# A change to a kernel

A Trainium2 kernel in raw Bass. Each change is traced through the code before it is run; then its result is given, and at the end why.

## The inputs

From the reference program:

~~~python
D_MODEL = 1024
BATCH = 1
SEQ = 1024
DEPTH = 1
CHUNK = 64
POOL_WIDTH = 1024
POOL_WINDOWS = (2, 4, 8, 16)
POOL_GROUPS = len(POOL_WINDOWS)
POOL_GROUP_WIDTH = POOL_WIDTH // POOL_GROUPS
HGRN_WIDTH = 1024
HGRN_EXPAND = 128
HGRN_HEADS = HGRN_WIDTH // HGRN_EXPAND
HGRN_HEAD_V = HGRN_WIDTH // HGRN_HEADS
MIX_WIDTH = POOL_WIDTH + HGRN_WIDTH
IN_WIDTH = 2 * POOL_WIDTH + 4 * HGRN_WIDTH
EPS = 1e-6
MIX_WIDTH_2 = D_MODEL
HEAD_DIM = 64
ATTN_WIDTH = MIX_WIDTH_2 // 2
ATTN_HEADS = ATTN_WIDTH // HEAD_DIM
SGU_WIDTH = MIX_WIDTH_2 - ATTN_WIDTH
SGU_GROUP_DIM = 64
SGU_GROUPS = SGU_WIDTH // SGU_GROUP_DIM
SGU_CHUNK = 128
DILATED_PATTERNS = ((128, 1), (512, 4), (2048, 16))
BLOCK_Q = 128
ROPE_THETA = 500000.0
ROT_DIM = HEAD_DIM // 4
ROT_HALF = ROT_DIM // 2
D_FF = ((8 * D_MODEL // 3 + 255) // 256) * 256
IN_PROJ_WIDTH = 3 * ATTN_WIDTH + 2 * SGU_WIDTH
RMS_EPS = 1e-6
LN_EPS = 1e-5
_drawn_inputs = setup_inputs
def setup_inputs(seed=0):
    out = dict(first_inputs(seed))
    for name, value in second_inputs(seed + 1).items():
        if name != "x":
            out[name + "_2"] = value
    return out
def setup_inputs(seed=0):
    import zlib
    import numpy as np
    out = dict(_drawn_inputs(seed))
    spreads = {}
    factors = {'ada_b': 3.178,
     'pool_scale': 12.975,
     'hgrn_norm_w': 10.055,
     'sgu_ln_gain_2': 6.401,
     'sgu_ln_bias_2': 35.819}
    for name, (base, spread) in spreads.items():
        noise = np.random.default_rng([zlib.crc32(name.encode()), seed]).standard_normal(out[name].shape)
        drawn = base * np.exp(spread * noise) if base else spread * noise
        out[name] = __import__('jax').numpy.asarray(drawn.astype(out[name].dtype))
    for name, factor in factors.items():
        out[name] = (out[name] * factor).astype(out[name].dtype)
    return out
~~~

## The kernel

This version passes the check below. Parts that the changes do not touch are left out, as marked.

~~~python
import math
from contextlib import ExitStack
import numpy as np
import concourse.bass as bass
import concourse.mybir as mybir
F32 = mybir.dt.float32
F32R = mybir.dt.float32r
I32 = mybir.dt.int32
ACT = mybir.ActivationFunctionType
ALU = mybir.AluOpType
AX = mybir.AxisListType
P = 128
# ... lines 13 to 16 left out
HALF = 512
# ... lines 18 to 61 left out
OUT = {name: a + 1 for a, name in enumerate(("U2", "U3", "C22", "U4", "C21", "C11", "C12"))}
# ... lines 63 to 65 left out
BANK_OF = {name: b for b, name in enumerate(FIRST_PRODUCTS)}
# ... lines 67 to 70 left out
D_OP = {name: a for a, name in enumerate(DOWN)}
# ... lines 72 to 108 left out
Q_POS = {n: a for a, n in enumerate(Q_ORDER_A)}
# ... lines 110 to 121 left out
def down_steps():
    return [(n, DOWN[n // DJ], n % DJ) for n in range(DN)]
TASKS = 11
SPAN_TASK = [4, 5, 7, 8, 9]
SPAN_BANK = [6, 7, 6, 7, 6]
TASK_BASE, TASK_U, TASK_O, TASK_MS = 3, 6, 10, 11
C_U, C_G, C_Q, C_F, C_V, C_GH = 0, 8, 16, 24, 32, 40
IN2_BLOCKS = [0, 4, 1, 2, 3]
IN2_SLOTS = [0, 2, 3, 1]
B_IQ, B_IK, B_IV, B_IU, B_IVS = [IN2_BLOCKS.index(_b) for _b in range(5)]
N_SGU, N_SGU_SQ, N_SGU_NORM = 8, 17, 28
T_ORDER = [4, 5, 6, 7, 0, 1, 2, 3]
PAIRS = [T_ORDER[2 * _r:2 * _r + 2] for _r in range(NT // 2)]
M_NORM, M_LN, M_SGU, M_ATT = (0, 1), 8, 9, 10
M_RES = [2, 11, 17]
T_BASE = [0, 2 * KT, 4 * KT, 5 * KT, 6 * KT]
T_END = 8 * KT
X_BANKS = 7
KEEP_WARM = 44
ACC_OPS = KT + 1
CHUNK_BUFS = 4
GATE_PARTS = 2 * KT + 2
def x_turn(half, k):
    return KT * (1 - half) + k
T_SLOTS = {2: [2, 3, 1]}
Q_ORDER = [4, 5, 6, 7, 0, 1, 2, 3]
Q_SLOT = {4: 0, 5: 1, 6: 0, 7: 1, 0: 0, 1: 1, 2: 0, 3: 1}
def program(nc, ap):
    ctx = ExitStack()
    with ctx:
        def sb(name, shape, dt=F32):
            return ctx.enter_context(nc.sbuf_tensor(name, shape, dt))
        def sem(name):
            return ctx.enter_context(nc.semaphore(name))
        h_hi = sb("h_hi", [P, KT, S], F32R)
        h_hi_at = nc.sbuf_base - KT * S * 4
        h_lo = sb("h_lo", [P, KT, S], F32R)
        h_lo_at = nc.sbuf_base - KT * S * 4
        w_raw = sb("w_raw", [P, RAW, 1024])
        w_raw_at = nc.sbuf_base - RAW * 1024 * 4
        w_hi = sb("w_hi", [P, 2, 1024], F32R)
        w_hi_at = nc.sbuf_base - 2 * 1024 * 4
        w_lo = sb("w_lo", [P, 2, 1024], F32R)
        w_lo_at = nc.sbuf_base - 2 * 1024 * 4
# ... lines 166 to 172 stand in the diff
        psum = ctx.enter_context(nc.psum_tensor("psum", [P, 8, HALF], F32))
        def rounded_pages(name, i, n):
            return nc.alloc_sbuf_tensor_at(name, [P, n * PAGE], F32R, offset=arena_at + i * PAGE * 4)
        t4_hi, t3_lo, t3_hi, t1_lo, t4_lo, t1_hi = [
            rounded_pages(name, i, 2).rearrange("p (k c) -> p k c", c=HALF)
            for name, i in (("t4_hi", 0), ("t3_lo", 4), ("t3_hi", 6), ("t1_lo", 8), ("t4_lo", 10), ("t1_hi", 12))]
        gw_more = rounded_pages("gw_more", 20, 3).rearrange("p (q e c) -> p q e c", e=2, c=HALF)
        def page(i, n=1):
            return arena[:, i * PAGE:(i + n) * PAGE]
        def tiles(i, n=NT):
            return page(i, n).rearrange("p (t c) -> p t c", c=PAGE)
        def two_banks(slot):
            return psum[:, 2 * slot:2 * slot + 2, :].rearrange("p b n -> p (b n)")
        def half_bank(n, half):
            return 0 if n == 1 and half == 0 else 4
        def col(name, i=0, n=1):
            return cols[:, VROW[name] + i:VROW[name] + i + n]
        silu_c = st[:, 0:8]
        c_col = silu_c
        mod = st[:, 8:24]
        mul_a = st[:, 24:32]
        lb = st[:, 32:40]
        one_lb = st[:, 40:48]
        lb_tmp = st[:, 48:56]
        ss = st[:, 56:72]
        ms = st[:, 72:80]
        rstd = st[:, 80:88]
        end_decay = st[:, 88:96]
        mean = st[:, 96:104]
        neg_max = st[:, 104:112]
        r_den = st[:, 112:120]
        pos = st[:, 120:128]
        sums = st[:, 128:136]
        ms_half0 = st[:, 136:144]
        ms_pair = [st[:, 144 + 4 * i:148 + 4 * i] for i in range(2)]
        rstd_pair = [st[:, 152 + 4 * i:156 + 4 * i] for i in range(2)]
        den_ = page(26)[:, 0:AH * NT]
        X0 = 0
        ADA = 8
        ACC = 26
        GATE_W = 25
        VECS, SQUARES = 20, 21
        WHOLE = [20, 21]
        FIRST_W = 22
        FIRST_RAW = 18
        GATE_ROW = 26
        NPOST = 25
        MIX = 0
        B_SIG, B_K, B_B, B_Q, B_QE, B_VT, B_V, B_KDT, B_KD, B_ATT = range(16, 26)
        B_SQ = 7
        B_S, B_D, B_K4, B_Q4 = 2, (3, 4, 5), 6, 1
        U_PAGES = [(16, 21), (17, 18)]
        S_A, S_B = 22, 24
        PW = [23, 19]
        RC = 20
        chunk_w = lambda c: page(ADA + 2 * (c % CHUNK_BUFS), 2).rearrange("p (k c) -> p k c", c=2 * P)
        chunk_acc = lambda c, e: page(ACC)[:, 2 * P * (2 * (c % 2) + e):2 * P * (2 * (c % 2) + e + 1)]
        first_ = rounded_pages("first_", FIRST_W, 4).rearrange("p (u e c) -> p u e c", e=2, c=PAGE)
# ... lines 231 to 236 stand in the diff
        mixp = [page(MIX + i) for i in range(16)]
        Y = tiles(16)
        XR = tiles(0)
        XO = tiles(8)
        o_c = {"C11": Y[:, 0:4, 0:HALF], "C12": Y[:, 0:4, HALF:], "C21": Y[:, 4:8, 0:HALF], "C22": Y[:, 4:8, HALF:]}
        o_raw = {"A11": [page(8 + j)[:, 0:HALF] for j in range(OJ)], "A21": [page(8 + j)[:, HALF:] for j in range(OJ)],
                 "A12": [page(j)[:, 0:HALF] for j in range(OJ)], "A22": [page(j)[:, HALF:] for j in range(OJ)]}
        spare = nc.alloc_sbuf_tensor_at("spare", [P, KT * S], F32, offset=h_hi_at).rearrange("p (k c) -> p k c", c=S)
        spare_lo = nc.alloc_sbuf_tensor_at("spare_lo", [P, KT * S], F32, offset=h_lo_at).rearrange("p (k c) -> p k c", c=S)
        o_raw["S3"] = [spare[:, j, 0:HALF] for j in range(OJ)]
        ob = {"B11": spare[:, :, HALF:], "B12": spare_lo[:, :, HALF:], "B22": spare_lo[:, :, 0:HALF], "B21": spare[:, :, 0:HALF]}
        ob.update({"T2": ob["B11"], "T4": ob["B11"], "T3": ob["B12"], "T1": ob["B12"]})
        O_A = {"P1": "A11", "P7": "S3", "P6": "A11", "P5": "A21", "P4": "A22", "P3": "A22", "P2": "A12"}
        oa_ring = nc.alloc_sbuf_tensor_at("oa_ring", [P, RAW * 1024], F32R, offset=w_raw_at).rearrange("p (s e c) -> p s e c", e=2, c=HALF)
        oa_last = rounded_pages("oa_last", 0, 8).rearrange("p (i e h c) -> p i e h c", e=2, h=2, c=HALF)
        def out_a(n):
            return [oa_ring[:, n % 4, e, :] if n < ON - 4 else oa_last[:, n % 4, e, 1, :] for e in range(2)]
        quarter = lambda x: x.rearrange("p a (b c) -> p (a b) c", c=HALF)
        q_tile = {"B11": quarter(w_raw[:, 0:2, :]), "B12": quarter(w_raw[:, 2:4, :]), "T2": page(0, 2).rearrange("p (j c) -> p j c", c=HALF), "T1": page(2, 2).rearrange("p (j c) -> p j c", c=HALF)}
        for name, at in (("B22", w_hi_at), ("B21", w_lo_at)):
            q_tile[name] = nc.alloc_sbuf_tensor_at("q_" + name, [P, 2048], F32, offset=at).rearrange("p (j c) -> p j c", c=HALF)
        Q_TILE = {"P1": "B11", "P7": "B12", "P6": "T2", "P5": "T1", "P4": "B11", "P3": "B22", "P2": "B21"}
        q_raw = {"A11": spare[:, 4:8, 0:HALF], "A21": spare[:, 4:8, HALF:], "A12": spare[:, 0:4, 0:HALF], "A22": spare[:, 0:4, HALF:],
                 "S3": page(20, 2).rearrange("p (j c) -> p j c", c=HALF)}
        qa_ring = rounded_pages("qa_ring", 8, 4).rearrange("p (s e c) -> p s e c", e=2, c=HALF)
        q_first = rounded_pages("q_first", 4, 4).rearrange("p (s e c) -> p s e c", e=2, c=HALF)
        qa_last = rounded_pages("qa_last", 12, 2).rearrange("p (s e c) -> p s e c", e=2, c=HALF)
        def q_a(n):
            if n in (24, 25):
                return [h_hi[:, 2 * n - 44 + e, HALF:] for e in range(2)]
            x = q_first[:, n] if n < QJ else qa_ring[:, n % 4] if n < QN - 2 else qa_last[:, n - (QN - 2)]
            return [x[:, e, :] for e in range(2)]
        def q_b2(n):
            return [h_lo[:, n % 8, e * HALF:(e + 1) * HALF] for e in range(2)]
        def in2_first(j, kk):
            if j < 2:
                return [x[:, j, kk * HALF:(kk + 1) * HALF] for x in (w_hi, w_lo)]
            return [oa_last[:, 2 * (j - 2) + kk, e, 0, :] for e in range(2)]
        def out_b(n):
            return [x[:, n % 4 // 2, n % 2 * HALF:(n % 2 + 1) * HALF] for x in (w_hi, w_lo)]
        vs_b, u_b, v_b, q_b, k_b = [page(4 * i, 4).rearrange("p (t c) -> p t c", c=ATT) for i in range(5)]
        SPAT, SPAT_T = 20, 21
        ROPE = page(22)
        ROPE_T = [page(23)[:, 0:512], page(23)[:, 512:1024], page(26)[:, 0:512]]
# ... lines 281 to 288 left out
        c11, c12, c21, c22 = [
            nc.alloc_sbuf_tensor_at(name, [P, 2 * PAGE], F32, offset=at + i * PAGE * 4).rearrange("p (t c) -> p t c", c=HALF)
# ... lines 291 to 299 left out
        as_raw = {name: halves(24, 2)[:, a, :] for a, name in enumerate(("S1", "S2", "S3", "S4"))}
# ... lines 301 to 314 left out
        x_lo["B12"] = nc.alloc_sbuf_tensor_at("b12_lo", [P, 2 * PAGE], F32R, offset=w_raw_at).rearrange("p (k c) -> p k c", c=HALF)
        r12 = page(6, 2).rearrange("p (k c) -> p k c", c=HALF)
        plain_a21 = rounded_pages("plain_a21", 26, 1)
        plain_w = {"A11": w_slot("S2"), "A12": w_slot("S1"), "A22": w_slot("A22"), "A21": [plain_a21[:, 0:HALF], plain_a21[:, HALF:]]}
        s_raw = {name: page(14 + a // 2)[:, (a % 2) * HALF:(a % 2 + 1) * HALF] for a, name in enumerate(("S1", "S2", "S3", "S4"))}
# ... lines 320 to 351 left out
        sq_done, ln_done, rs_done, o1_done, o_done = (sem("sq_done"), sem("ln_done"), sem("rs_done"),
# ... lines 353 to 407 left out
        def _(sp):
# ... lines 409 to 425 left out
            for s, c in enumerate((C_F, C_GH, C_V, C_Q)):
# ... lines 427 to 429 left out
            for s, c in enumerate((C_F, C_GH, C_V, C_Q)):
# ... lines 431 to 478 left out
            for i, g in enumerate(G_ORDER):
# ... lines 480 to 512 left out
            for b, blk in enumerate(IN2_BLOCKS):
# ... lines 514 to 636 left out
        def _(pool):
            unit_scale = ones[:].rearrange("p (a n) -> p a n", a=1).to_broadcast([P, KT, P])
            def split(u, s, landed, after, by_act=0):
# ... lines 640 to 642 left out
                if after is not None:
# ... lines 644 to 715 left out
            for a, s in enumerate(IN2_SLOTS):
# ... lines 717 to 778 left out
            for a, name in enumerate(("A11", "A21", "A12", "A22")):
# ... lines 780 to 811 left out
            def pair_lo(i, par):
                for q, name in enumerate(PRODUCTS):
# ... lines 814 to 824 left out
        def _(pe):
# ... lines 826 to 848 left out
            def transposes(n, src, order=range(KT), ready=None):
                ring = T_SLOTS[n]
                for a, k in enumerate(order):
                    if ready is not None and ready[a]:
# ... lines 853 to 855 left out
                    for t in range(NT):
                        o = two_banks(ring[a % len(ring)])[:, t * P:(t + 1) * P]
# ... lines 858 to 862 left out
            def transpose_half(n, half, ks, src=None):
                for k in ks:
# ... lines 865 to 867 left out
                    for a in range(4):
                        t = 4 * half + a
                        mm = pe.transpose(psum[:, half_bank(n, half) + k % 4, a * P:(a + 1) * P], (Y if src is None else src)[:, t, k * P:(k + 1) * P], ident[:])
# ... lines 871 to 892 left out
            def chunk_sums(c):
                pe.wait_ge(ada_acc, ACC_OPS * (c + 1))
                pe.wait_ge(mod_done, max(2 * c, 1))
                for a in range(2):
                    mm = pe.matmul(acc_mm[:, 2 * c + a:2 * c + a + 1], chunk_acc(c, 0)[:, a * P:(a + 1) * P], ones[:, 0:1], start=True, stop=True)
# ... lines 898 to 908 left out
            for _ in range(KEEP_WARM):
                pe.matmul(psum[:, X_BANKS, 0:P], ones[:], ones[:], start=True, stop=True)
# ... lines 911 to 924 left out
            def task_t0(h):
                pe.wait_ge(vt_done, h + 1)
                if not (type(h) is int and h == 0):
                    pe.wait_ge(ln_done, h)
                for i in range(NT):
                    mm = pe.transpose(blocks128(two_banks(2), i), blocks128(page(B_VT), i), ident[:])
                mm.then_inc(task_full, 1)
            def task_t1(h):
                pe.wait_ge(kdec_done, h + 1)
                if not (type(h) is int and h == 0):
                    pe.wait_ge(o1_done, h)
                for i in range(NT):
                    mm = pe.transpose(blocks128(two_banks(3), i), blocks128(page(B_KDT), i), ident[:])
                mm.then_inc(task_full, 1)
            def task_base(h):
                pe.wait_ge(v_done, h + 1)
                pe.wait_ge(kq4_done, 2 * h + 2)
                for i in range(NT):
                    mm = pe.matmul(blocks128(two_banks(2), i), blocks128(page(B_K4), i), blocks128(page(B_Q4), i), start=True, stop=True)
                mm.then_inc(task_full, 1)
            def task_span(h, j):
                if j < 2:
                    pe.wait_ge(kd_done, h + 1)
                else:
                    pe.wait_ge(pick_done, NL * h + (j - 1))
                pe.wait_ge(lvl_done, NL * h + j + 1)
                w = SPANS[j]
                for i in range(NT):
                    kq = blocks128(page(B_D[j % 3]), i)
                    late = kq.rearrange("p (n u w) -> p n u w", u=2, w=w)[:, :, 1, :]
                    rows = 64 if w == 64 else P
                    o = psum[0:rows, SPAN_BANK[j], 64 * i:64 * (i + 1)].rearrange("p (n w) -> p n w", w=w)
                    mm = pe.matmul(o, kq[:, 0:rows], late, start=True, stop=True)
                mm.then_inc(task_full, 1)
            def task_u(h):
                pe.wait_ge(base_done, h + 1)
                pe.wait_ge(kd_done, h + 1)
                for i in range(NT - 1):
                    mm = pe.matmul(blocks128(two_banks(2), i), blocks128(KD, i), blocks128(V, i), start=True, stop=True)
                mm.then_inc(task_full, 1)
            def task_o(h):
                pe.wait_ge(pick_done, NL * h + NL)
                pe.wait_ge(s_done, (NT - 1) * h + NT - 1)
                pe.wait_ge(qe_done, h + 1)
                for i in range(NT):
                    mm = pe.matmul(blocks128(two_banks(3), i), blocks128(V, i), blocks128(ATTN, i), start=True, stop=(i == 0))
                    if i:
# ... lines 972 to 980 stand in the diff
                z(0, 0)
                if not first:
                    task_o(h - 1)
                z(0, 1)
                if not first:
                    task_ms(h - 1)
                z(1, 0)
                task_t0(h)
                task_t1(h)
                z(1, 1)
                task_base(h)
                task_span(h, 0)
                z(2, 0)
                task_span(h, 1)
                task_u(h)
                z(2, 1)
                task_span(h, 2)
                z(3, 0)
                task_span(h, 3)
                z(3, 1)
                task_span(h, 4)
            for i in range(2 * KT - X_BANKS, 2 * KT):
                pe.wait_ge(*xt_taken(i))
            for k in range(KT):
                if k + 1 < KT:
                    chunk_sums(k + 1)
                if k < KT - 1:
                    pe.wait_ge(first_ready, 2 * k + 2)
                else:
                    ready(3)
                pe.wait_ge(hi_done, 2 * k + 2)
                pe.wait_ge(lo_done, 2 * k + 2)
                for u in range(3):
                    for half in range(2):
                        mm = first_k(u, half, k)
                    if k == KT - 1:
                        mm.then_inc(w_used, 1)
                first_k(3, 0, k)
            pe.wait_ge(mod_done, 2 * KT + 1)
            for k in range(KT):
                mm = first_k(3, 1, k)
            mm.then_inc(w_used, 1)
            def gate_rows():
                pe.wait_ge(gate_acc, GATE_PARTS)
                pe.wait_ge(pmix_done, 4)
                for n in range(2):
                    mm = pe.matmul(psum[:, 6 + n, :], ones[:], page(ACC)[:, n * HALF:(n + 1) * HALF], start=True, stop=True)
                mm.then_inc(mod_mm, 1)
            def z_half(it, j, half):
                if half == 0:
                    if type(it) is int and j == 1:
# ... lines 1032 to 1034 left out
                mm = fm_half(j % 2, two_banks(j % 2), half)
# ... lines 1036 to 1045 left out
            def pool_unit(g, j):
                pool_slot(g, j)
                z_unit(U_POOL + 4 * g + j, j, two_banks(j % 2))
# ... lines 1049 to 1066 left out
            def pool_half(j, half):
# ... lines 1068 to 1070 left out
                mm = fm_half(j % 2, two_banks(j % 2), half)
# ... lines 1072 to 1134 left out
            for a, j in enumerate(IN2_SLOTS):
# ... lines 1136 to 1141 left out
            def tm_block(u, js, on_last, free, order=range(NT)):
                for j in js:
                    pe.wait_ge(w_ready, u + (j + 1))
                    for kk in range(2):
                        k = 2 * j + kk
                        for a, t in enumerate(order):
                            if k == 0 and free is not None:
# ... lines 1149 to 1157 left out
            for g in range(SGU_G):
                mm = pe.transpose(blocks128(two_banks(0), g), blocks128(page(SPAT), g), ident[:])
# ... lines 1160 to 1164 left out
            def qk_pair(m):
# ... lines 1166 to 1169 left out
                for c0 in range(0, w, HALF):
                    c1 = min(c0 + HALF, w)
                    o = [two_banks(e)[:, c0:c1] for e in range(2)]
# ... lines 1173 to 1182 left out
            def p_t(n):
# ... lines 1184 to 1186 left out
                for j in range(n // AH + 1):
                    mm = pe.transpose(blocks128(two_banks(2), j), blocks128(probs[n % 4], j), ident[:])
                mm.then_inc(pt_full, 1)
            def pv(n):
# ... lines 1191 to 1194 left out
                for j in range(i + 1):
                    mm = pe.matmul(two_banks(3)[:, h * P:(h + 1) * P], blocks128(probs_t[n % 2], j),
                                   v_b[:, j, (h // 2) * P:(h // 2 + 1) * P], start=(j == 0), stop=(j == i))
                mm.then_inc(pv_full, 1)
            def q_transpose(k):
                for t in range(NT):
                    mm = pe.transpose(blocks128(two_banks(Q_SLOT[k]), t), (att_o, u_b)[k // 4][:, t, (k % 4) * P:(k % 4 + 1) * P], ident[:])
# ... lines 1202 to 1338 left out
            for q, name in enumerate(SECOND_PRODUCTS):
# ... lines 1340 to 1356 left out
            def gu_pair(i):
                for q, name in enumerate(PRODUCTS):
# ... lines 1359 to 1399 left out
        def _(act):
# ... lines 1401 to 1418 left out
            A(lb_tmp, ones[:, 0:8], ACT.Sqrt)
# ... lines 1420 to 1422 left out
            def take_hi(n, mul=None, order=range(KT)):
                for a, k in enumerate(order):
                    act.wait_ge(tr_full, T_BASE[n] + a + 1)
                    src = two_banks(T_SLOTS[n][a % len(T_SLOTS[n])])
                    if mul is None:
# ... lines 1428 to 1435 left out
            def x_square(i, t):
# ... lines 1437 to 1439 left out
                A(page(SQUARES), tiles(X0)[:, t, :], ACT.Square, accum_out=ss[:, t:t + 1]).then_inc(ss_done, 2)
# ... lines 1441 to 1452 left out
            for i, t in enumerate((4, 5)):
                x_square(i, t)
            x_root(1)
            for i, t in enumerate((0, 1)):
# ... lines 1457 to 1472 left out
                act.wait_ge(mod_done, 2 * k + 3)
                for half in (1, 0):
                    act.wait_ge(*xt_taken(x_turn(half, k)))
                A(h_hi[:, k, :], spare_lo[:, k, :], ACT.Identity, scale=mul_a[:, k:k + 1], bias=mod[:, k:k + 1]).then_inc(hi_done, 1)
                if k >= 2:
                    act.wait_ge(lo_done, 2 * k - 2)
                A(page(WHOLE[k % 2]), spare_lo[:, k, :], ACT.Identity, scale=mul_a[:, k:k + 1], bias=mod[:, k:k + 1]).then_inc(hi_done, 1)
                if k + 2 == KT // 2:
                    act.wait_ge(lnrow_in, 64)
                if k + 2 < KT:
                    first_round(k + 2)
            act.wait_ge(lb_step, 1)
            A(lb_tmp, lb_tmp, ACT.Exp).then_inc(silu_done, 1)
            bB, qe, vt = page(B_B), page(B_QE), page(B_VT)
            def span_exp(h, j):
                act.wait_ge(d_done, NL * h + j + 1)
                A(page(B_D[j % 3]), page(B_D[j % 3]), ACT.Exp).then_inc(e_done, 1)
            def base_exp(h):
                act.wait_ge(d4_done, h + 1)
                A(page(B_K4), page(B_Q4), ACT.Exp, scale=-1.0).then_inc(e4_done, 1)
                A(page(B_Q4), page(B_Q4), ACT.Exp).then_inc(e4_done, 1)
            def front(it, z0):
                act.wait_ge(w_used, z0 + 1)
                if not (type(it) is int and it == 0):
                    act.wait_ge(fc_done, it)
                A(page(B_SIG), two_banks(0), ACT.Sigmoid).then_inc(sig_done, 1)
            def gate_sig(it):
                act.wait_ge(w_used, 4 * it + 2)
                A(mix_slot(it), two_banks(1), ACT.Sigmoid).then_inc(gsig_done, 1)
            def log_f(it):
                act.wait_ge(fc_done, it + 1)
                A(bB, bB, ACT.Ln).then_inc(lf_done, 1)
            def decays(it):
                act.wait_ge(b_done, it + 1)
                A(end_decay, bB.rearrange("p (c t) -> p c t", t=P)[:, :, P - 1], ACT.Exp).then_inc(end_done, 1)
                act.wait_ge(dk_done, it + 1)
                A(page(B_KDT), page(B_KDT), ACT.Exp).then_inc(ek_done, 1)
            def take_q(it, z0, slot=1):
                act.wait_ge(w_used, z0 + 4)
                if not (type(it) is int and it == 0):
                    act.wait_ge(lvl_done, NL * it)
                copy(page(B_Q), two_banks(slot)).then_inc(q_done, 1)
            def take_v(it, z0, slot=0):
                act.wait_ge(w_used, z0 + 3)
# ... lines 1517 to 1526 stand in the diff
                act.wait_ge(task_full, TASKS * h + 1)
                copy(page(B_V), two_banks(2)).then_inc(v_done, 1)
                act.wait_ge(task_full, TASKS * h + 2)
# ... lines 1530 to 1535 stand in the diff
                A(page(B_SQ), two_banks(2), ACT.Ln, scale=1.0 / P, bias=EPS).then_inc(ln_done, 1)
                act.wait_ge(ln_done, h + 1)
                A(page(B_SQ), page(B_SQ), ACT.Exp, scale=-0.5).then_inc(rs_done, 1)
            def mix_slot(it):
                return arena[:, bass.ds((MIX + 8 + it) * PAGE, PAGE)]
            front(0, 0)
            gate_sig(0)
            take_v(0, 0, 2)
            log_f(0)
            take_q(0, 0, 3)
            decays(0)
            def step(it):
                h = it - 1
                begin(h)
                front(it, 4 * it)
                if not (type(it) is int and it == 1):
                    o_norm(h - 1)
                take_vk(h)
                span_exp(h, 2)
                gate_sig(it)
                span_exp(h, 3)
                span_exp(h, 4)
                take_v(it, 4 * it)
                log_f(it)
                take_q(it, 4 * it)
                decays(it)
            step(1)
            with act.Fori(2, HEADS) as it:
                step(it)
            def pool_in(g, j):
                act.wait_ge(w_used, U_POOL + 4 * g + j + 1)
                if j % 2 == 0:
                    if g >= 2:
                        act.wait_ge(pm_full, 2 * (g - 2) + 2)
                    copy(page(U_PAGES[g % 2][j // 2]), two_banks(0)).then_inc(pu_done, 1)
                else:
                    A(mixp[2 * G_ORDER[g] + j // 2], two_banks(1), ACT.Sigmoid).then_inc(pgs_done, 1)
            h = HEADS - 1
            begin(h)
            act.wait_ge(fc_done, HEADS)
            pool_in(0, 0)
            o_norm(h - 1)
            take_vk(h)
            act.dma_start(page(PW[0]).rearrange("p (g c d) -> p g c d", g=2, c=2),
# ... lines 1580 to 1587 left out
            o_squares(h)
# ... lines 1589 to 1598 left out
            def take_p1(i, par):
                act.wait_ge(gp_done, NPR * i + 1)
                copy(p1_of[par], psum[:, BANK_OF["A11"], :]).then_inc(p1_done, 2 if type(i) is int and i == 1 else 1)
# ... lines 1602 to 1606 left out
            def out_hi(n, name, j):
# ... lines 1608 to 1612 left out
                if x is not None:
# ... lines 1614 to 1617 left out
            def out_square(name, t, i, col_, e=0):
# ... lines 1619 to 1621 left out
                A(page((24, 25)[e])[:, 0:HALF], o_c[name][:, t, :], ACT.Square, accum_out=ss[:, col_:col_ + 1]).then_inc(ysq_done, 1)
# ... lines 1623 to 1630 left out
            def out_x(pair, e=0):
                x = (XO, XR)[e]
                for a, t in enumerate(PAIRS[pair]):
                    act.wait_ge(res_done, NT * e + 2 * pair + a + 1)
                    act.wait_ge(ss_done, (NT, 32)[e] + 2 * pair + a)
                    A(page(25), x[:, t, :], ACT.Square, accum_out=ss[:, t:t + 1]).then_inc(ss_done, 1)
# ... lines 1637 to 1703 left out
            def gelu(b, dst, kw):
                for a, t in enumerate(T_ORDER):
# ... lines 1706 to 1712 left out
            for t in range(NT):
                if t:
                    act.wait_ge(var_done, 4 + t)
                A(JUNK3, vs_b[:, t, :], ACT.Square, bias=mean[:, t:t + 1], accum_out=ss[:, t:t + 1]).then_inc(var_done, 1)
# ... lines 1717 to 1719 left out
            copy(page(SPAT_T), two_banks(0)).then_inc(spat_tr, 1)
            take_hi(2)
            N = AH * NT
            def pt_copy(n):
# ... lines 1724 to 1727 left out
                copy(probs_t[n % 2][:, 0:w], two_banks(2)[:, 0:w]).then_inc(pt_done, 1)
            def mix_square(x, i, t, col_):
                act.wait_ge(ss_done, 16 + i)
                A(JUNK3, x[:, t, :], ACT.Square, accum_out=ss[:, col_:col_ + 1]).then_inc(ss_done, 1)
            def q_raw_copy(k):
                act.wait_ge(tr_full, T_BASE[3] + Q_ORDER.index(k) + 1)
                A(spare[:, k, :], two_banks(Q_SLOT[k]), ACT.Identity, scale=cols[:, VROW["attn_out_norm_2"] + k:VROW["attn_out_norm_2"] + k + 1]).then_inc(hi_done, 2)
            def q_hi_a(n, name, j):
# ... lines 1736 to 1740 left out
                if x is not None:
# ... lines 1742 to 1747 left out
            def q_hi_b(n, name, j):
# ... lines 1749 to 1751 left out
                if x is not None:
# ... lines 1753 to 1756 left out
            for n in range(N + 2):
# ... lines 1758 to 1777 left out
                if n == N - 1:
                    A(lb_tmp, ones[:, 0:8], ACT.Sqrt)
# ... lines 1780 to 1814 left out
            def q_x(t):
                i = T_ORDER.index(t)
                act.wait_ge(res_done, NT + i + 1)
                A(Y[:, t, :], XR[:, t, :], ACT.Square, accum_out=ss[:, t:t + 1]).then_inc(ss_done, 1)
                act.dma_start(x_mid[1][t], XR[:, t, :]).then_inc(spilled_a if i < 4 else spilled_b if t < 2 else spilled[1], 16)
            def q_square(t):
                act.wait_ge(o_sums, Q_C0 + Q_C11[t])
                act.wait_ge(ysq_done, 24 + 2 * t)
                A(page(25), Y[:, t, :], ACT.Square, accum_out=ss[:, NT + t:NT + t + 1]).then_inc(ysq_done, 2)
# ... lines 1824 to 1876 left out
            def b_taken(k):
                act.wait_ge(tr_full, T_BASE[4] + KT + 2 * k + 2)
                for e, name in enumerate(("B12", "B22")):
# ... lines 1880 to 1882 left out
            def t_hi(k):
                for a, (name, raw) in enumerate((("T1", r11), ("T3", r22), ("T2", t2_raw))):
# ... lines 1885 to 1931 left out
            def gu_pair(i, par, order, then, settled, ahead=False):
                for q, name in enumerate(order):
# ... lines 1934 to 1957 left out
            def square(y, t, col_, ready, i):
                act.wait_ge(sums_out, OUT0 + ready)
                act.wait_ge(ysq_done, 32 + i)
                A(h_lo[:, 7, 0:HALF], y[:, t, :], ACT.Square, accum_out=ss[:, col_:col_ + 1]).then_inc(ysq_done, 1)
# ... lines 1962 to 1964 left out
            for n in range(4, DN):
                round_a(n)
                round_b(n)
                if n == DJ:
                    A(lb_tmp, ones[:, 0:8], ACT.Sqrt)
# ... lines 1970 to 1985 left out
        def _(dve):
# ... lines 1987 to 1996 left out
            def take_lo(n, mul=None, order=range(KT)):
                for a, k in enumerate(order):
                    dve.wait_ge(hi_done, T_BASE[n] + a + 1)
                    src = two_banks(T_SLOTS[n][a % len(T_SLOTS[n])])
                    hi = h_hi[:, k, :].bitcast(F32)
                    if mul is None:
# ... lines 2003 to 2011 left out
            dve.memset(ones[:], 1.0).then_inc(ones_set, 1)
# ... lines 2013 to 2067 left out
            for i, t in enumerate((6, 7)):
# ... lines 2069 to 2073 left out
            for i, t in enumerate((2, 3)):
# ... lines 2075 to 2099 left out
            def gate_g(it):
                dve.wait_ge(gsig_done, it + 1)
                m = arena[:, bass.ds((MIX + 8 + it) * PAGE, PAGE)]
                TT(m, m, two_banks(1), ALU.mult).then_inc(g_done, 1)
# ... lines 2104 to 2111 left out
            def decay_sums(it):
                dve.wait_ge(lf_done, it + 1)
                for c in range(NT):
                    x = dve.tensor_tensor_scan(b_chunks[:, c, :], ones[:], b_chunks[:, c, :], 0.0, ALU.mult, ALU.add)
# ... lines 2116 to 2124 left out
            def span_d(h, j):
                w = SPANS[j]
                d, b4 = halves(page(B_D[j % 3]), w), halves(bb, w)
# ... lines 2128 to 2134 left out
                TT(page(B_K4)[:, 0:S // BASE], b4[:, :, 0], b4[:, :, BASE - 1], ALU.add).then_inc(d4_ref, 1)
                dve.wait_ge(d4_ref, h + 1)
                ref = page(B_K4)[:, 0:S // BASE].rearrange("p (n a) -> p n a", a=1).to_broadcast([P, S // BASE, BASE])
                STT(x.rearrange("p (n w) -> p n w", w=BASE), ref, -0.5, b4, ALU.mult, ALU.add).then_inc(d4_done, 1)
            def base_kq(h):
                dve.wait_ge(e4_done, 2 * h + 2)
                TT(page(B_K4), page(B_K4), kk_, ALU.mult).then_inc(kq4_done, 1)
                TT(page(B_Q4), page(B_Q4), qq, ALU.mult).then_inc(kq4_done, 1)
            def span_kq(h, j):
                w = SPANS[j]
                e, k4, q4 = halves(page(B_D[j % 3]), w), halves(kk_, w), halves(qq, w)
                dve.wait_ge(e_done, NL * h + j + 1)
                TT(e[:, :, 0, :], e[:, :, 0, :], k4[:, :, 0, :], ALU.mult)
                TT(e[:, :, 1, :], e[:, :, 1, :], q4[:, :, 1, :], ALU.mult).then_inc(lvl_done, 1)
            att3 = page(B_ATT).rearrange("p (i t) -> p i t", t=P)
            base_mask = lvl_mask[:, 0:P].rearrange("p (a t) -> p a t", a=1).to_broadcast([P, NT, P])
            def base_pick(h):
                dve.wait_ge(const_in, 32)
                dve.wait_ge(att_zero, 1)
                dve.wait_ge(task_full, TASKS * h + TASK_BASE)
                dve.copy_predicated(att3, base_mask, two_banks(2).rearrange("p (i t) -> p i t", t=P)).then_inc(base_done, 1)
            def pick(h, j, at):
                w = SPANS[j]
                dve.wait_ge(const_in, 32)
                dve.wait_ge(task_full, at[j][0])
                dve.wait_ge(pick_done if j else base_done, at[j][1])
                nb = P // (2 * w)
                data = psum[:, SPAN_BANK[j], :]
                m = lvl_mask[:, P + 64 * j:P + 64 * (j + 1)]
                if w == 64:
                    to = page(B_ATT).rearrange("p (n u w) -> p n u w", u=2, w=w)[0:64, :, 1, :]
                    dve.tensor_copy(to, data[0:64].rearrange("p (n w) -> p n w", w=w)).then_inc(pick_done, 1)
                else:
                    to = page(B_ATT).rearrange("p (i n u w) -> p i n u w", i=NT, u=2, w=w)[:, :, :, 1, :]
                    data = data.rearrange("p (i n w) -> p i n w", i=NT, w=w)
                    m = m.rearrange("p (a n w) -> p a n w", a=1, w=w).to_broadcast([P, NT, nb, w])
                    dve.copy_predicated(to, m, data).then_inc(pick_done, 1)
            def states(h):
                dve.wait_ge(task_full, TASKS * h + TASK_U)
                dve.wait_ge(end_done, h + 1)
                sst = page(B_S)
                for c in range(NT - 1):
                    u = two_banks(2)[:, c * P:(c + 1) * P]
                    if c == 0:
                        dve.tensor_copy(sst[:, 0:P], u).then_inc(s_done, 1)
# ... lines 2180 to 2185 stand in the diff
                span_d(h, 0)
# ... lines 2187 to 2192 stand in the diff
                if not (type(h) is int and h == 0):
                    back_3(h - 1)
                span_kq(h, 1)
                span_d(h, 2)
                base_pick(h)
                span_kq(h, 2)
                pick(h, 0, at)
                span_d(h, 3)
                gate()
                pick(h, 1, at)
                span_d(h, 4)
                states(h)
                span_kq(h, 3)
                span_kq(h, 4)
                pick(h, 2, at)
                f()
                pick(h, 3, at)
                pick(h, 4, at)
            def back_3(h):
                dve.wait_ge(rs_done, h + 1)
                t1 = page(B_SQ)
                STT(t1, two_banks(3), col("hgrn_norm_w"), t1, ALU.mult, ALU.mult).then_inc(o1_done, 1)
                dve.wait_ge(o1_done, h + 1)
                dve.wait_ge(g_done, h + 1)
                m = arena[:, bass.ds((MIX + 8 + h) * PAGE, PAGE)]
                TT(m, m, t1, ALU.mult).then_inc(o_done, 1)
            gate_f(0)
            gate_g(0)
            decay_sums(0)
            decayed_keys(0)
            dve.memset(page(B_ATT), 0.0).then_inc(att_zero, 1)
            def step(it):
                def next_f():
                    gate_f(it)
                    decay_sums(it)
                spans(it - 1, lambda: gate_g(it), next_f)
                decayed_keys(it)
            for it in range(1, HEADS):
                step(it)
            def pool_gate(g, j):
                dve.wait_ge(pgs_done, 2 * g + j + 1)
                m = mixp[2 * G_ORDER[g] + j]
                TT(m, m, two_banks(1), ALU.mult).then_inc(pg_done, 1)
            steps = [0]
            def wstep(x):
                x.then_inc(win_step, 1)
                steps[0] += 1
                dve.wait_ge(win_step, steps[0])
            def window(g, c):
                dve.wait_ge(pu_done, 2 * g + c + 1)
                u = page(U_PAGES[g % 2][c])
                src, w = u, 1
                for a in range(G_ORDER[g] + 1):
                    dst = page((S_A, S_B)[a % 2])
                    dve.tensor_copy(dst[:, 0:w], src[:, 0:w]).then_inc(win_step, 1)
                    steps[0] += 1
                    wstep(TT(dst[:, w:S], src[:, w:S], src[:, 0:S - w], ALU.add))
                    src, w = dst, 2 * w
                dve.wait_ge(rc_in, 16)
                wstep(TT(src[:, 0:w], src[:, 0:w], page(RC)[:, 16 * G_ORDER[g]:16 * G_ORDER[g] + w], ALU.mult))
                TT(u[:, 0:w], src[:, 0:w], u[:, 0:w], ALU.subtract).then_inc(win_step, 1)
                steps[0] += 1
                STT(u[:, w:S], src[:, w:S], 1.0 / w, u[:, w:S], ALU.mult, ALU.subtract).then_inc(pd_done, 1)
                dve.wait_ge(pd_done, 2 * g + c + 1)
            def pool_out(g):
                for dt in range(2):
                    dve.wait_ge(pm_full, 2 * g + dt + 1)
                    dve.wait_ge(pg_done, 2 * g + dt + 1)
                    m = mixp[2 * G_ORDER[g] + dt]
                    STT(m, two_banks(2 + dt), col("pool_scale", 2 * G_ORDER[g] + dt), m, ALU.mult, ALU.mult).then_inc(pmix_done, 1)
            def gate_sum(m):
                k, h = m // 2, m % 2
                acc = page(ACC)[:, h * HALF:(h + 1) * HALF]
                dve.wait_ge(gate_in[h], 16 * (k + 1))
                if k:
                    dve.wait_ge(gate_acc, m - 1)
                if k == 0:
                    TS(acc, gate_part[h], silu_c[:, 0:1], None, ALU.mult).then_inc(gate_acc, 1)
                elif k < KT:
                    STT(acc, gate_part[h], silu_c[:, k:k + 1], acc, ALU.mult, ALU.add).then_inc(gate_acc, 1)
                else:
                    TT(acc[0:1, :], acc[0:1, :], gate_part[h][0:1, :], ALU.add).then_inc(gate_acc, 1)
            def gate_rows():
                dve.wait_ge(mod_mm, KT + 2)
                dve.wait_ge(row_in, 32)
                TT(gate_row, two_banks(3), page(NPOST), ALU.mult).then_inc(mod_done, 1)
            gate_sums = {(1, 1): range(0, 5), (2, 0): range(5, 10), (2, 1): range(10, 14), (3, 0): range(14, 18)}
            h = HEADS - 1
# ... lines 2281 to 2286 stand in the diff
            for g in range(1, GROUPS):
                for c in range(2):
                    window(g, c)
                    if g > 1 or c:
                        pool_gate(g, c)
                    for m in gate_sums.get((g, c), ()):
                        gate_sum(m)
                if g == GROUPS - 1:
                    gate_rows()
                pool_out(g - 1)
            def take_b11(mul, ks):
                for k in ks:
                    name = ("B11", "B21")[k // 4]
                    dve.wait_ge(hi_done, T_BASE[4] + k + 1)
                    STT(x_lo[name][:, k % 4, :], psum[:, 4 + k % 4, :], mul(k), x_hi[name][:, k % 4, :].bitcast(F32),
                        ALU.mult, ALU.subtract).then_inc(lo_done, 1)
            def out_lo(n, name, j):
                dve.wait_ge(o_hi, 2 * n + 1)
                hi, lo = out_a(n)
                TT(lo, o_raw[O_A[name]][j], hi.bitcast(F32), ALU.subtract).then_inc(oa_lo, 1)
            def product_sum(p, t):
                bank = psum[:, 4 * (p % 2) + t, :]
                c11_, c12_, c21_, c22_ = [o_c[x][:, t, :] for x in ("C11", "C12", "C21", "C22")]
                dve.wait_ge(o_step, (p + 1) * OJ if p < NPR - 1 else ON - O_TAIL + t + 1)
                if p == 1:
                    dve.wait_ge(o_p1, O_BASE + t + 1)
                    TT(c21_, bank, c11_, ALU.add).then_inc(o_sums, 1)
                elif p == 2:
                    TT(c12_, bank, c11_, ALU.add).then_inc(o_sums, 1)
                elif p == 3:
                    dve.wait_ge(o_sums, O_BASE + O_C["U3"] + t + 1)
                    TT(c22_, bank, c21_, ALU.add).then_inc(o_sums, 1)
                    TT(c12_, bank, c12_, ALU.add).then_inc(o_sums, 1)
                elif p == 4:
                    TT(c21_, c21_, bank, ALU.subtract).then_inc(o_sums, 1)
                elif p == 5:
                    dve.wait_ge(o_sums, O_BASE + O_C["C22"] + 2 * t + 2)
                    TT(c12_, bank, c12_, ALU.add).then_inc(o_sums, 1)
                else:
                    TT(c11_, bank, c11_, ALU.add).then_inc(o_sums, 1)
            def u3_sum(t):
                c21_ = o_c["C21"][:, t, :]
                TT(c21_, psum[:, t, :], c21_, ALU.add).then_inc(o_sums, 1)
            def out_row(name, t, i, e=0):
# ... lines 2331 to 2337 left out
            def out_ms(r, y, x, e=0):
                m = ms_pair[r % 2]
                if y is not None:
# ... lines 2341 to 2344 left out
                if x is not None:
# ... lines 2346 to 2349 left out
            def out_rstd(r, y, x, e=0):
                m, rs, X = ms_pair[r % 2], rstd_pair[r % 2], (XO, XR)[e]
                dve.wait_ge(sqrt_done, M_RES[e] + r + 1)
                cs = slice(0 if y is not None else 2, 4 if x is not None else 2)
                dve.reciprocal(rs[:, cs], m[:, cs]).then_inc(rstd_done, 1)
                dve.wait_ge(rstd_done, M_RES[e] + r + 1)
                if x is not None:
                    t = PAIRS[x][0]
                    TS(Y[:, t, :], X[:, t, :], rs[:, 2:3], None, ALU.mult).then_inc(xn_done, 1)
                if y is not None:
                    for a, t in enumerate(PAIRS[y]):
# ... lines 2361 to 2472 left out
            def in2_copy(b, dst, scale):
                if b == 0:
                    dve.wait_ge(spilled[0], 16 * NT)
                for a, t in enumerate(T_ORDER):
# ... lines 2477 to 2480 left out
                    if scale is None:
# ... lines 2482 to 2522 left out
            def q_raw_copy(k):
                dve.wait_ge(tr_full, T_BASE[3] + Q_ORDER.index(k) + 1)
                TS(spare[:, k, :], two_banks(Q_SLOT[k]), cols[:, VROW["attn_out_norm_2"] + k:VROW["attn_out_norm_2"] + k + 1], None, ALU.mult).then_inc(lo_done, 2)
# ... lines 2526 to 2532 left out
            for n in range(AH * NT):
# ... lines 2534 to 2538 left out
                dve.tensor_tensor_reduce(probs[n % 4][:, 0:w], two_banks(n % 2)[:, 0:w], BIAS[:, PAGE - w:PAGE], -1.0, F_BIG,
# ... lines 2540 to 2725 left out
            def sum_next(i, par, name):
# ... lines 2727 to 2734 left out
                order = SECOND_PRODUCTS if type(i) is int and i == 1 else PRODUCTS
# ... lines 2736 to 2931 left out
def constants():
# ... lines 2933 to 2935 left out
    for j, w in enumerate(SPANS):
# ... lines 2937 to 2944 left out
    return {
        "k_ident": np.eye(P, dtype=np.float32),
        "k_level_mask": mask,
        "k_tril": np.tril(np.ones((P, P), np.float32)),
# ... lines 2949 to 2970 left out
~~~

## The check

Each version is built for the chip and then run in the instruction-level simulator with its race detector on. The run must end, and the outputs must be finite and agree with the reference within bounds. A version can fail by a data race, a semaphore race, a deadlock, NaN or inf, wrong values, a read of memory that it has not written, or a refusal by the build. The simulator fills memory that was never written with NaN and refuses most reads of bytes that still belong to an earlier tile.

## Change 1, to the kernel above

~~~diff
--- before.py
+++ after.py
@@ -166,7 +166,8 @@
         arena = sb("arena", [P, 27 * PAGE])
         arena_at = nc.sbuf_base - 27 * PAGE * 4
         ident = sb("ident", [P, P])
-        ones = sb("ones", [P, P])
+        ones_r = sb("ones_r", [P, P], F32R)
+        ones = nc.alloc_sbuf_tensor_at("ones", [P, P], F32, offset=nc.sbuf_base - P * 4)
         cols = sb("cols", [P, VROWS])
         lvl_mask = sb("lvl_mask", [P, P + NL * 64], I32)
         st = sb("st", [P, 160])
@@ -231,6 +232,7 @@
         first_hi, first_lo = [first_[:, :, e, :] for e in range(2)]
         first_raw = page(FIRST_RAW, 2).rearrange("p (u c) -> p u c", c=PAGE)
         first_raw_k = lambda s: (first_raw if s < 2 else w_raw)[:, s, :].rearrange("p (k c) -> p k c", c=P)
+        sq_hi, sq_lo = [rounded_pages(name, i, 1)[:] for name, i in (("sq_hi", B_D[2]), ("sq_lo", B_SQ))]
         gate_part = [page(GATE_W)[:, h * HALF:(h + 1) * HALF] for h in range(2)]
         acc_mm = psum[:, X_BANKS, P:P + 2 * KT]
         gate_row = page(GATE_ROW)
@@ -972,9 +974,10 @@
                         mm = pe.matmul(blocks128(two_banks(3), i), blocks128(SST, i - 1), blocks128(page(B_QE), i), start=False, stop=True)
                 mm.then_inc(task_full, 1)
             def task_ms(h):
-                pe.wait_ge(sq_done, h + 1)
-                for half in range(2):
-                    mm = pe.matmul(psum[:, 4 + half, :], ones[:], page(B_SQ)[:, half * HALF:(half + 1) * HALF], start=True, stop=True)
+                pe.wait_ge(sq_done, 3 * h + 3)
+                for e, sq in enumerate((sq_hi, sq_lo)):
+                    for half in range(2):
+                        mm = pe.matmul(psum[:, 4 + half, :], ones_r[:], sq[:, half * HALF:(half + 1) * HALF], start=(e == 0), stop=(e == 1))
                 mm.then_inc(task_full, 1)
             def head(h, z):
                 first = type(h) is int and h == 0
@@ -1517,10 +1520,10 @@
                 copy(vt, two_banks(slot)).then_inc(vt_done, 1)
             def begin(h):
                 base_exp(h)
+                if not (type(h) is int and h == 0):
+                    o_squares(h - 1)
                 span_exp(h, 0)
                 span_exp(h, 1)
-                if not (type(h) is int and h == 0):
-                    o_squares(h - 1)
                 act.wait_ge(b_done, h + 1)
                 A(qe, bB, ACT.Exp).then_inc(eb_done, 1)
             def take_vk(h):
@@ -1530,6 +1533,7 @@
                 copy(page(B_KD), two_banks(3)).then_inc(kd_done, 1)
             def o_squares(h):
                 act.wait_ge(task_full, TASKS * h + TASK_O)
+                A(sq_hi, two_banks(3), ACT.Square).then_inc(sq_done, 1)
                 A(page(B_SQ), two_banks(3), ACT.Square).then_inc(sq_done, 1)
             def o_norm(h):
                 act.wait_ge(task_full, TASKS * h + TASK_MS)
@@ -2180,6 +2184,9 @@
                     else:
                         dve.wait_ge(s_done, (NT - 1) * h + c)
                         STT(sst[:, c * P:(c + 1) * P], sst[:, (c - 1) * P:c * P], end_decay[:, c:c + 1], u, ALU.mult, ALU.add).then_inc(s_done, 1)
+            def squares_lo(h):
+                dve.wait_ge(sq_done, 3 * h + 2)
+                TT(sq_lo, page(B_SQ), sq_hi.bitcast(F32), ALU.subtract).then_inc(sq_done, 1)
             def spans(h, gate, f):
                 at = [(TASKS * h + SPAN_TASK[j], NL * h + j if j else h + 1) for j in range(NL)]
                 base_d(h)
@@ -2187,6 +2194,8 @@
                 span_d(h, 1)
                 dve.wait_ge(q_done, h + 1)
                 base_kq(h)
+                if not (type(h) is int and h == 0):
+                    squares_lo(h - 1)
                 span_kq(h, 0)
                 dve.wait_ge(eb_done, h + 1)
                 TT(qe, qe, qq, ALU.mult).then_inc(qe_done, 1)
@@ -2281,6 +2290,7 @@
             spans(h, lambda: pool_gate(0, 0), lambda: pool_gate(0, 1))
             dve.wait_ge(task_full, TASKS * h + TASK_O)
             window(0, 0)
+            squares_lo(h)
             window(0, 1)
             back_3(h)
             pool_gate(1, 0)
~~~

### Trace

1. Diff, in order.
 - `ones_r` becomes the 512-byte-per-partition F32R allocation, and `ones` an F32 tensor at `nc.sbuf_base - P * 4`.
 - `sq_hi`, `sq_lo` are F32R names on arena pages 5 (`B_D[2]`) and 7 (`B_SQ`).
 - `task_ms` waits for `sq_done` 3h+3 and issues four matmuls into banks 4 and 5.
 - `begin` has `o_squares(h - 1)` before the two span exps.
 - `o_squares` writes page 5 and then page 7, with one increment each.
 - `squares_lo` on Vector waits for 3h+2, rewrites page 7 in place, and increments.
 - `spans` calls `squares_lo(h - 1)` after `base_kq(h)`.
 - The tail calls `squares_lo(7)` between `window(0, 0)` and `window(0, 1)`.

2. `ones` address. `ones_r` has P*4 = 512 bytes per partition, and the base is read right after that allocation, in the same form as `arena_at`. Both names therefore cover the same bytes and SBUF use does not grow. `dve.memset(ones[:], 1.0)` fills them. Is anything written under the name `ones_r`? No printed line does so, but the bytes are 1.0 as fp32, which no rounding alters. The earlier `pe.matmul(... ones[:], ones[:] ...)` reads the same bytes long before `task_ms`. The Trainium skill does not state a rule about which name must produce an F32R operand, so a builder objection remains a residual risk, not a finding.

3. Operands of `task_ms`. Both operands are F32R, and each output is 512 fp32 columns, one bank. Order: bank 4 start, bank 5 start, bank 4 add, bank 5 add. The Trainium skill's PSUM page states that the first matmul flag clears bits only in its own 2 KiB bank, so bank 5's start does not disturb bank 4. The sum is ones·hi + ones·lo, finite and close to the fp32 value: `sq_lo` is full square minus rounded square.

4. Semaphore values. Head 0: ACT raises `sq_done` to 1 and 2, Vector waits for 2 and raises it to 3, PE waits for 3. Head 4: ACT 13, 14; Vector waits 3*4+2 = 14 and raises to 15; PE waits 15. Head 7: ACT 22, 23; Vector waits 23; PE waits 24. Could ACT's increment for head h+1 overtake Vector's for head h? `o_squares(h+1)` waits for `TASKS*(h+1)+10`, and PE issues that after `task_ms(h)`, which needed 3h+3. The increments form a chain.

5. Page 5 before the write. Span j uses `B_D[j % 3]`, so only j=2 uses page 5. Does `A(sq_hi, ...)` for head h-1 overwrite keys still being read? `o_squares` waits for task 10 of that head. Task 7, `task_span(h-1, 2)`, is earlier on PE, and matmuls complete in program order, so its reads are over. The Vector and ACT writes of page 5 for that span preceded it through `lvl_done`.

6. Page 5 after the write. The next writer is `span_d(h, 2)`. On Vector it follows `back_3(h - 1)`, which waits `rs_done` h. That comes from `o_norm(h-1)`, which waits `TASKS*(h-1)+11`, raised by the last matmul of `task_ms`. Both the PE read and the `squares_lo` read are finished. `span_exp(h, 2)` is behind `d_done`, also later.

7. Page 7. ACT writes the full square, Vector subtracts in place at equal addresses after 3h+2, PE reads after 3h+3, and `o_norm` overwrites after task 11. The prior reader is `back_3(h-1)`'s last multiply. `o_squares(h)` waits for `task_o(h)`, which needs `s_done` and `pick_done` of head h, and Vector issues those after `back_3(h-1)`. Closed.

8. Moved ACT block. Can `begin(h)` wedge with `o_squares(h-1)` first? Take h=1. ACT finishes `base_exp(1)` and waits for task_full 10. PE's `task_o(0)` needs `pick_done` 5, `s_done` 7, `qe_done` 1, all from `spans(0)`. None depends on `span_exp(1, 0)`. Vector meanwhile does `span_d(1,0)`, `span_d(1,1)` and `base_kq(1)`; the latter needs `e4_done` 4, raised by `base_exp(1)`, which is still ahead of the wait. `squares_lo(0)` follows, PE passes `task_ms(0)`, and `span_kq(1,0)` gets its exp. Head 4 repeats this with larger counts. The waits inside `z` are left out, but `task_o` already sat behind `z(0, 0)`.

9. Protection of `qe`. `A(qe, bB, ACT.Exp)` must follow `task_o(h-1)`'s read of page `B_QE`. The wait in `o_squares` still stands before it. Two span exps moved after that wait, and they only touch pages 3 and 4 behind `d_done`.

10. PSUM banks 6 and 7. Two ACT squares now read them. `task_t1(h)` overwrites them only after `o1_done` h, from `back_3(h-1)`, which is behind `rs_done`. Does Vector read these banks at the same time? Its picks of head h-1 precede `task_o`, and `squares_lo` has only SBUF operands, both starting at partition 0. No bank is shared.

11. Tail. `squares_lo(7)` waits 23. `window(0, 0)` before it needs `pu_done` 1 from `pool_in(0, 0)`, which ACT issues before `o_squares(7)`. Lines around `o_squares(7)` are left out. Pool units of group 0 need `pool_gate(0, 0)`, inside `spans(7)`, already issued. Windows write 22, 24 and the U pages, never 5 or 7.

12. Can a pool gate page land on 5 in the tail? `mixp[5]` is the second page of the group with `G_ORDER` 2. `G_ORDER` is left out. Group 0's pages are gated during `spans(7)` with pages 2 to 5 live, so it cannot be 2 in a passing kernel: page 4, once gated, would be overwritten by `span_d(7, 4)`. For a later group the sigmoid follows a unit reusing banks 2 and 3, whose previous content `pool_gate(1, 0)` or later reads; that gate stands after `back_3(7)`, hence after `task_ms(7)`. The `pool_slot` wait itself is unseen, but bank reuse demands it.

13. Weighing. No fault appears. The riskiest new access is `sq_hi` on page 5, closed by `dve.wait_ge(rs_done, h + 1)` in `back_3` ahead of `span_d(h, 2)`. What remains is the builder's view of `ones_r` and the omitted tail lines. The forecast is that the version passes.

Verdict before the run: it passes the check (chance of passing: 82 in 100).

### Result

The version read memory that it had not written, or went out of bounds.

~~~text
RuntimeError: Attempt to read data for sbuf tensor ones_r (id: 13) accessed memory that's potentially conflicting with
  - ones_49 (line 170, 
~~~

## Trying a fix

The message refuses a read under the name `ones_r` because those bytes belong to `ones_49`, the tensor made at line 170; its end is cut. Line 170 is the change's `ones = nc.alloc_sbuf_tensor_at(...)`, at the same 512 bytes per partition. `dve.memset(ones[:], 1.0)` fills them as `ones`; nothing printed writes `ones_r`, yet `task_ms` reads `ones_r[:]`. Correct values do not transfer ownership. A repair needs one tensor for both views, written through the F32R name. A bitcast view costs no space. A memset of eight `r_den` columns, then a broadcasting copy, gives an F32R write; `att_zero` can order the two, with the wait in `base_pick` raised to 2. The same slip is absent from `sq_hi` and `sq_lo`: each is written under its own name before PE reads it.

~~~diff
--- before.py
+++ after.py
@@ -168,5 +168,5 @@
         ident = sb("ident", [P, P])
         ones_r = sb("ones_r", [P, P], F32R)
-        ones = nc.alloc_sbuf_tensor_at("ones", [P, P], F32, offset=nc.sbuf_base - P * 4)
+        ones = ones_r[:].bitcast(F32)
         cols = sb("cols", [P, VROWS])
         lvl_mask = sb("lvl_mask", [P, P + NL * 64], I32)
@@ -2014,5 +2014,7 @@
                     STT(h_lo[:, k, half * HALF:(half + 1) * HALF], psum[:, half_bank(n, half) + k % 4, :], mul(k), at,
                         ALU.mult, ALU.subtract).then_inc(lo_done, 1)
-            dve.memset(ones[:], 1.0).then_inc(ones_set, 1)
+            dve.memset(r_den, 1.0).then_inc(att_zero, 1)
+            dve.wait_ge(att_zero, 1)
+            dve.tensor_copy(ones_r[:].rearrange("p (n w) -> p n w", w=16), r_den.rearrange("p (n a) -> p n a", a=1).to_broadcast([P, 8, 16])).then_inc(ones_set, 1)
             def small_vectors():
                 dve.wait_ge(mod_mm, 1)
@@ -2155,5 +2157,5 @@
             def base_pick(h):
                 dve.wait_ge(const_in, 32)
-                dve.wait_ge(att_zero, 1)
+                dve.wait_ge(att_zero, 2)
                 dve.wait_ge(task_full, TASKS * h + TASK_BASE)
                 dve.copy_predicated(att3, base_mask, two_banks(2).rearrange("p (i t) -> p i t", t=P)).then_inc(base_done, 1)
~~~

All reads of the ones now use tensor `ones_r`, which the copy writes in full: 8 columns times 16 repeats is 128. `ones_set` still rises once, after the copy. `att_zero` goes to 1 at the small memset and to 2 at the `page(B_ATT)` memset, for which `base_pick` waits. SBUF and semaphore totals are unchanged. Left-out uses of `att_zero` or `r_den`, or a hidden fault in the squares path, are the risks; a pass remains likely. Chance of passing: 77 in 100.

The patched version passed the check.

The run confirms that the read of `ones_r` is accepted once it shares one tensor with `ones`; the patched version was not run on a chip. The patch quiets an ownership check: the same bytes hold 1.0 as before. "written through the F32R name" is more than the message asks, and the run did not test the copy, its wait or the `att_zero` change alone. They add Vector work and order at the start. That `r_den` and `att_zero` are free there rests on left-out lines.

## Why change 1 failed

The deciding rule comes from the check's own statement: most reads of bytes that still belong to an earlier tile are refused, even if they hold the right values. Before the change there was no second name: `ones` was filled and read as one tensor, so the rule had nothing to refuse.

Only the checker objects. By the code, both names give the same address, already filled with 1.0. The Trainium skill's SBUF page describes an operand as a start address with steps and counts, with no tensor name in it. A chip run of either version: not run.

The trace in hindsight. Step 2 went wrong. It asked the deciding question, "Is anything written under the name `ones_r`?", and answered "No printed line does so". It then dismissed the point because the bytes are 1.0. That assumed the simulator judges a read by its bytes and address, although the check says it also refuses most reads of bytes that still belong to another tile. The step also looked for a builder objection when the ownership rule is the simulator's. Step 13 carried the error on: "No fault appears" is false, and the access that failed was the read of `ones_r`, not the write of `sq_hi` on page 5.

Pairing each new F32R name with its writer would have shown the odd one out: `A(sq_hi, ...)` and `TT(sq_lo, ...)` write theirs, and `ones_r` has a reader and no printed writer.

Step 12 also overreached. It closed an unseen `pool_slot` wait with "bank reuse demands it", which is an inference and not a line. The semaphore counts of step 4 (3, 15 and 24 for heads 0, 4 and 7) recount correctly.

To carry over. When a change adds a second tensor name over existing bytes, check for each read that its bytes were last written under that same tensor or a view of it; equal address and correct values do not satisfy this simulator.
